# A change to a kernel

A Trainium2 kernel in raw Bass. Each change is traced through the code before it is run; then its result is given, and at the end why.

## The inputs

From the reference program:

~~~python
D_MODEL = 1024
BATCH = 1
SEQ = 1024
DEPTH = 2
CTX_LEN = 256
GRID_W = 64
N_MIXERS = 2
NA_HEADS = 16
NA_HEAD_DIM = D_MODEL // NA_HEADS
NA_WIN_ROWS = 8
NA_WIN_COLS = 16
DIFF_HEADS = 8
DIFF_HEAD_DIM = D_MODEL // (2 * DIFF_HEADS)
ROPE_THETA = 10000.0
Q_BLOCK = 128
N_EXPERTS = 16
N_GROUPS = 4
EXPERTS_PER_GROUP = N_EXPERTS // N_GROUPS
TOP_K = 2
D_EXPERT = 1024
N_MOD = 6
NORM_EPS = 1e-6
N_NA_LAYERS = (DEPTH + 1) // 2
N_DIFF_LAYERS = DEPTH // 2
kernel_name = "hybrid_natten_diffattn_grouped_moe_dit"
_drawn_inputs = setup_inputs
def setup_inputs(seed: int = 0) -> dict:
    key = jax.random.key(seed)
    ks = jax.random.split(key, 19)
    d = D_MODEL
    inv = d ** -0.5
    def normal(k, shape, std):
        return jax.random.normal(k, shape, jnp.float32) * std
    return {
        "x": normal(ks[0], (BATCH, SEQ, d), 1.0),
        "c": normal(ks[1], (BATCH, d), 1.0),
        "ctx": normal(ks[2], (BATCH, CTX_LEN, d), 1.0),
        "c_ctx": normal(ks[3], (d,), 1.0),
        "mod_w": normal(ks[4], (DEPTH, d, N_MOD * d), 0.5 * inv),
        "mod_b": normal(ks[5], (DEPTH, N_MOD * d), 0.02),
        "norm_mix": 1.0 + normal(ks[6], (DEPTH, d), 0.02),
        "norm_ffn": 1.0 + normal(ks[7], (DEPTH, d), 0.02),
        "w_qkv": normal(ks[8], (DEPTH, d, 3 * d), inv),
        "w_o": normal(ks[9], (DEPTH, d, d), inv),
        "na_rpb": normal(ks[10], (N_NA_LAYERS, NA_HEADS, 2 * NA_WIN_ROWS - 1, 2 * NA_WIN_COLS - 1), 0.1),
        "diff_lambda": normal(ks[11], (N_DIFF_LAYERS, 4, DIFF_HEAD_DIM), 0.1),
        "diff_subln": 1.0 + normal(ks[12], (N_DIFF_LAYERS, 2 * DIFF_HEAD_DIM), 0.02),
        "router_w": normal(ks[13], (d, N_EXPERTS), inv),
        "router_b": normal(ks[14], (N_EXPERTS,), 0.01),
        "expert_w_gate": normal(ks[15], (DEPTH, N_EXPERTS, d, D_EXPERT), inv),
        "expert_w_up": normal(ks[16], (DEPTH, N_EXPERTS, d, D_EXPERT), inv),
        "expert_w_down": normal(ks[17], (DEPTH, N_EXPERTS, D_EXPERT, d), D_EXPERT ** -0.5),
        "final_norm": 1.0 + normal(ks[18], (d,), 0.02),
    }
def setup_inputs(seed=0):
    import zlib
    import numpy as np
    out = dict(_drawn_inputs(seed))
    spreads = {}
    factors = {'norm_mix': 3.398, 'na_rpb': 4.908, 'diff_subln': 8.0, 'final_norm': 2.908}
    for name, (base, spread) in spreads.items():
        noise = np.random.default_rng([zlib.crc32(name.encode()), seed]).standard_normal(out[name].shape)
        drawn = base * np.exp(spread * noise) if base else spread * noise
        out[name] = jnp.asarray(drawn.astype(out[name].dtype))
    for name, factor in factors.items():
        out[name] = (out[name] * factor).astype(out[name].dtype)
    return out
~~~

## The kernel

This version passes the check below. Parts that the changes do not touch are left out, as marked.

~~~python
import math
from contextlib import ExitStack
from dataclasses import dataclass
import concourse.bass as bass
import numpy as np
from concourse import mybir
F32 = mybir.dt.float32
I32 = mybir.dt.int32
ACT = mybir.ActivationFunctionType
ALU = mybir.AluOpType
AX = mybir.AxisListType
P = 128
D = 1024
KD = D // P
SEQ, CTX = 1024, 256
LT, CT = SEQ // P, CTX // P
NT = LT + CT
NTOK = SEQ + CTX
GRID_W = 64
HALF = 512
NMOD = 6
NE, NG, EPG = 16, 4, 4
# ... lines 23 to 27 left out
WIN_ROWS, WIN_COLS = 8, 16
# ... lines 29 to 41 left out
BEHIND = FIXED - FIRST[1]
# ... lines 43 to 48 left out
ROOM_MAX = max(max(r) for r in ROOMS)
ROOM0 = max(r[0] for r in ITEMS)
LAM_INIT = 0.8 - 0.6 * math.exp(-0.3 * (2 - 1))
C_ID, C_TRI, C_ONE, C_PERM = 0, 128, 256, 384
C_EDGE = 512
C_INT = C_EDGE + P
C_P4 = C_INT + NEAR
C_P16 = C_P4 + NG
C_THR = C_P16 + NE
C_IOTA = C_THR + 16
C_HALF = C_IOTA + 64
C_KEY = C_HALF + 16
# ... lines 61 to 63 left out
C_ALL = C_RANK + 2 * NE
def shape_constants():
# ... lines 66 to 75 left out
    c[:, C_EDGE:C_INT] = np.repeat(np.where(rows, 0, NEG), BLOCK_W, axis=1)
    m = np.arange(3 * BLOCK_W)
    cols = (m[None] >= qc[:, None]) & (m[None] < qc[:, None] + WIN_COLS)
    both = rows[:, None, :, None] & cols.reshape(P, 3, 1, BLOCK_W)
    c[:, C_INT:C_P4] = np.where(both, 0, NEG).reshape(P, -1)
# ... lines 81 to 107 left out
class Steps:
    def __init__(self, eng, sem, base=0):
        self.eng, self.sem, self.base, self.n = eng, sem, base, 0
    def then(self, ins):
        ins.then_inc(self.sem, 1)
        self.n += 1
        self.eng.wait_ge(self.sem, self.base + self.n)
# ... lines 115 to 122 left out
def build(nc, a):
    out = a["out"]
    dram = lambda name, shape, dt=F32: nc.dram_tensor(name, shape, dt, kind="Internal").ap()
    mods = dram("mods", [2, 2, NMOD * D])
# ... lines 127 to 131 left out
    top = ExitStack()
# ... lines 133 to 136 left out
    def sb(c, name, shape, dt=F32):
        return c.enter_context(nc.sbuf_tensor(unique(name), shape, dt))
    stage_sems = []
    software = {"x_gathered", *(f"y_in{n}" for n in range(LT))}
    def sem(c, name):
        handle = nc.alloc_semaphore(name=unique(name))
        if name not in software:
            stage_sems.append(handle)
        return handle
    with top:
        con = sb(top, "con", [P, C_ALL])
        rows = sb(top, "rows", [P, 4, D])
        ss = sb(top, "ss", [P, NT])
        std = sb(top, "std", [P, NT])
        rstd = sb(top, "rstd", [P, NT])
# ... lines 152 to 155 left out
        bank = lambda n, c0=0, c1=HALF: ps[:, n * HALF + c0:n * HALF + c1]
        ident = con[:, C_ID:C_ID + P]
        router_bias = con[:, C_EDGE:C_EDGE + NE]
        part_sum = con[:, C_EDGE + NE:C_EDGE + 2 * NE]
# ... lines 160 to 162 left out
        QUART = 32
        UNIT = 4 * HALF
        cq = sb(top, "c_columns", [P, KD, QUART])
        def unit_rows(eng, tile, l, u, done, store):
            for q in range(4):
                flat = slice(u * UNIT + q * HALF, u * UNIT + (q + 1) * HALF)
                part = tile[q * QUART:q * QUART + 2, :]
                if store:
                    eng.dma_start(mods[l, :, flat], part).then_inc(done, 16)
                else:
                    eng.dma_start(part, a["mod_b"][l, flat].partition_broadcast(2)).then_inc(done, 16)
        def unit_norm(eng, tile, l, u, done):
            src = a["norm_mix" if u == 0 else "norm_ffn"][l]
            for h in range(2):
                q = h + (2 if u == 0 else 0)
                eng.dma_start(tile[q * QUART:q * QUART + 2, :], src[h * HALF:(h + 1) * HALF].partition_broadcast(2)).then_inc(done, 16)
        def modulation():
            with ExitStack() as c:
                cc = sb(c, "cc", [P, 2, KD])
                W = sb(c, "mod_pieces", [P, 4, 2, UNIT])
                acc = sb(c, "mod_rows", [P, HALF])
                gn = sb(c, "mod_norm", [P, HALF])
                s_c, s_b, s_gn, s_con = (sem(c, n) for n in ("c_in", "bias_in", "mod_norm_in", "con_in"))
                w_in = [sem(c, f"modw_in{n}") for n in range(4)]
                s_cz, s_act, s_mm, s_add, s_rows, s_bc = (sem(c, n) for n in (
# ... lines 188 to 190 left out
                def _(sp):
# ... lines 192 to 194 left out
                    for n in range(4):
                        sp.dma_start(W[:, n], src[:, 2 * n:2 * n + 2, 0:UNIT]).then_inc(w_in[n], 16)
                @block.scalar
                def _(act):
                    act.dma_start(con[:, :], a["consts"]).then_inc(s_con, 16)
# ... lines 200 to 225 left out
                def _(dve):
# ... lines 227 to 237 left out
                    nc.vector.scalar_tensor_tensor(out=v, in0=v, scalar=1.0, in1=gn[2 * QUART:P, :], op0=ALU.add, op1=ALU.mult).then_inc(s_rows, 1)
# ... lines 239 to 251 left out
        def mix_norm(l, source, hT, wq, w_in):
            T = NT
            with ExitStack() as c:
                junk = sb(c, "junk", [P, D])
                diag = sb(c, "rstd_diagonal", [P, 2, P])
                s_ss, s_rstd, s_sc, s_x, s_tr, s_eva, s_evd = (sem(c, n) for n in (
                    "ss_done", "rstd_done", "h_scaled", "x_added", "h_transposed", "hT_low", "hT_high"))
                if source is None:
                    loads = X_LOADS
                    s_toep = sem(c, "toep_out")
                else:
                    YR = 5
                    y = sb(c, "y_pair", [P, YR, 2, D])
                    s_c = sem(c, "y_sum")
                    s_in = [sem(c, f"y_in{n}") for n in range(YR)]
                block = c.enter_context(nc.Block())
                col = lambda t: slice(t * P, (t + 1) * P)
                tbank = lambda t: 3 + 2 * (t % 2)
# ... lines 270 to 276 left out
                def _(sp):
                    if source == "combine":
                        sp.wait_ge(s_ss, 2)
# ... lines 280 to 288 left out
                def _(pe):
# ... lines 290 to 293 left out
                    def scaled_columns(t):
                        pe.wait_ge(s_sc, t + 1)
                        if t >= 2:
                            emptied(t - 1)
                        for k in range(KD):
                            m = nc.tensor.matmul(bank(tbank(t) + k // 4, (k % 4) * P, (k % 4 + 1) * P), x[:, t, k * P:(k + 1) * P], diag[:, t % 2, :],
                                                 start=True, stop=True)
                            if k % 4 == 3:
                                m.then_inc(s_tr, 1)
                    for u in step_range:
                        if at(u, L_TR):
                            scaled_columns(u - L_TR)
                        if u in (8, 9, 12, 13):
# ... lines 307 to 310 left out
                            project_chunk(bank(EARLY_BANK[n]), hT, wq, *EARLY[n])
                @block.scalar
                def _(act):
                    for u in step_range:
                        if at(u, L_SQ):
                            t = u - L_SQ
                            if t:
                                act.wait_ge(s_ss, t)
                            if source is None:
                                for n, (t0, t1) in enumerate(loads):
                                    if t == t0:
                                        act.wait_ge(s_xin[n], 16 * (t1 - t0))
                            else:
                                act.wait_ge(s_x, t + 1)
                            nc.scalar.activation(junk[:, :], x[:, t, :], ACT.Square, accum_out=ss[:, t:t + 1]).then_inc(s_ss, 1)
                        if at(u, L_EV):
                            t = u - L_EV
                            act.wait_ge(s_tr, 2 * t + 1)
                            for b in range(on_act(t)):
                                if b:
                                    act.wait_ge(s_tr, 2 * t + 2)
                                for k in range(4 * b, 4 * b + 4):
                                    m = nc.scalar.activation(hT[:, k, col(t)], bank(tbank(t) + b, (k % 4) * P, (k % 4 + 1) * P), ACT.Identity,
# ... lines 334 to 336 left out
                def _(dve):
                    for u in step_range:
                        if source == "combine" and at(u, 0):
# ... lines 340 to 343 left out
                            nc.vector.tensor_tensor(x[:, u, :], x[:, u, :], y0, ALU.add).then_inc(s_x, 1)
                        if at(u, L_SC):
                            t = u - L_SC
                            if t >= 2:
                                dve.wait_ge(s_tr, 2 * (t - 2) + 2)
                            dve.wait_ge(s_rstd, 2 * t + 2)
                            nc.vector.tensor_scalar(diag[:, t % 2, :], ident, rstd[:, t:t + 1], None, ALU.mult).then_inc(s_sc, 1)
                        if at(u, L_EV) and on_act(u - L_EV) == 1:
                            t = u - L_EV
                            dve.wait_ge(s_tr, 2 * t + 2)
                            for k in range(4, KD):
                                m = nc.vector.tensor_scalar(hT[:, k, col(t)], bank(tbank(t) + 1, (k % 4) * P, (k % 4 + 1) * P),
# ... lines 356 to 358 left out
                def _(pool):
                    def gather(t):
                        if t >= YR:
                            pool.wait_ge(s_x, t - YR + 1)
# ... lines 363 to 367 left out
                    for u in step_range:
                        if at(u, L_RS):
                            t = u - L_RS
                            pool.wait_ge(s_ss, t + 1)
                            nc.gpsimd.tensor_scalar(std[:, t:t + 1], ss[:, t:t + 1], 1.0 / D, EPS, ALU.mult, ALU.add).then_inc(s_rstd, 1)
                            pool.wait_ge(s_rstd, 2 * t + 1)
# ... lines 374 to 389 stand in the diff
                free = wq[:, :, :, :].rearrange("p j k n -> p (j k n)")
                t2 = free[:, 0:HK * HALF].rearrange("p (k n) -> p k n", n=HALF)
                u = free[:, HK * HALF:HK * HALF + HALF]
# ... lines 393 to 397 left out
                o_s = [wo[:, h * HK:(h + 1) * HK, D + n * P:D + (n + 1) * P] for h in range(2) for n in range(2)]
                s_rows, s_y, s_g, s_x, s_ss, s_rstd, s_sc, s_h, s_tr, s_eva, s_evd, s_rt, s_lp, s_rw, s_ps = (sem(c, n) for n in (
# ... lines 400 to 405 stand in the diff
                col = lambda t: slice((t % 2) * P, (t % 2 + 1) * P)
                tbank = lambda t: 3 + 2 * (t % 2)
                scale_row = lambda t: ab[:, 2 * (t >= LT), :]
                shift_row = lambda t: ab[:, 2 * (t >= LT) + 1, :]
# ... lines 410 to 413 left out
                def _(sp):
                    for v in range(streams):
                        for n, r in enumerate((4, 3)):
                            sp.dma_start(ab[:, 2 * v + n, :], mods[l, v, r * D:(r + 1) * D].partition_broadcast(P)).then_inc(s_rows, 16)
                    for n in range(2):
# ... lines 419 to 426 stand in the diff
                @block.tensor
                def _(pe):
# ... lines 429 to 432 left out
                    def step(p, i):
                        n = 7 * p + i
                        A, B = 2 * p, 2 * p + 1
                        if i == 0:
                            if p:
                                pe.wait_ge(s_c, 7 * p - 3)
                            product(n, branch(A, 0), w11)
                        elif i == 1:
                            if p:
                                pe.wait_ge(s_c, 7 * p - 1)
                            product(n, branch(A, 1), w21)
# ... lines 444 to 459 left out
                            product(n, o_s[2], t3)
                        else:
# ... lines 462 to 514 stand in the diff
                        act.wait_ge(s_rt, t + 1)
                        nc.scalar.activation(logit_parts[:, t % 2, :], bank(7, 2 * P, 3 * P), ACT.Copy).then_inc(s_lp, 1)
                    def take_low(t):
                        act.wait_ge(s_tr, 2 * t + 1)
                        if t >= 2:
                            act.wait_ge(s_rt, t - 1)
                        nc.scalar.activation(hT[:, 0:4, col(t)], bank(tbank(t)).rearrange("p (k n) -> p k n", n=P), ACT.Copy).then_inc(s_eva, 1)
                    def square(t):
# ... lines 523 to 529 stand in the diff
                        if p:
                            act.wait_ge(s_c, 7 * p)
                        nc.scalar.activation(u, bank(7 * p % 3), ACT.Copy).then_inc(s_tk, 1)
                        if p:
                            square(B)
                            take_low(A)
                            take_parts(A)
# ... lines 537 to 548 stand in the diff
                    v = nc.vector
                    def out_sum(p, n):
                        A, B = 2 * p, 2 * p + 1
# ... lines 552 to 555 left out
                        if n == 0:
                            m = v.tensor_tensor(o_s[0], branch(B, 0), branch(B, 1), ALU.add)
                        elif n == 1:
                            m = v.tensor_tensor(o_s[1], o_s[0], branch(A, 0), ALU.subtract)
                        elif n == 2:
                            m = v.tensor_tensor(o_s[3], branch(A, 1), o_s[1], ALU.subtract)
                        else:
                            m = v.tensor_tensor(o_s[2], branch(A, 0), branch(B, 0), ALU.subtract)
                        m.then_inc(s_os, 1)
                    def free_gated(p, n):
                        if p:
                            dve.wait_ge(s_x, 4 * (p - 1) + n + 1)
# ... lines 568 to 573 left out
                    def take_high(t):
                        dve.wait_ge(s_tr, 2 * t + 2)
                        if t >= 2:
                            dve.wait_ge(s_rt, t - 1)
# ... lines 578 to 590 stand in the diff
                    dve.wait_ge(wo_in, 16 * (4 + streams))
                    v.tensor_tensor(t3, w22, w12, ALU.subtract).then_inc(s_wt, 1)
                    dve.wait_ge(s_wt, 1)
# ... lines 594 to 598 left out
                    out_sum(0, 3)
                    dve.wait_ge(s_wt, 3)
                    v.tensor_tensor(t4, w21, t2, ALU.subtract).then_inc(s_wt, 1)
# ... lines 602 to 608 stand in the diff
                        free_gated(p, 0)
                        summed(p, 1, tmp[:, 0, :], u)
                        gated(p, 0, 1, low)
                        summed(p, 2, u, u)
                        dve.wait_ge(s_c, 7 * p + 2)
                        summed(p, 3, w, u)
                        if more:
# ... lines 616 to 621 stand in the diff
                        summed(p, 4, tmp[:, 1, :], w)
                        gated(p, 1, 4, high)
                        if more:
# ... lines 625 to 631 left out
                        else:
                            scaled(A)
# ... lines 634 to 636 left out
                        gated(p, 3, 7, low)
                        if more:
                            scaled(A)
# ... lines 640 to 651 stand in the diff
                        t, side = ((2 * p, low), (2 * p, high), (2 * p + 1, high), (2 * p + 1, low))[n]
                        pool.wait_ge(s_g, 4 * p + n + 1)
                        xs = x[:, t, side]
                        nc.gpsimd.tensor_tensor(xs, xs, tmp[:, n, :], ALU.add).then_inc(s_x, 1)
                    def root(t):
                        pool.wait_ge(s_ss, t + 1)
                        nc.gpsimd.tensor_scalar(std[:, t:t + 1], ss[:, t:t + 1], 1.0 / D, EPS, ALU.mult, ALU.add).then_inc(s_rstd, 1)
# ... lines 659 to 683 stand in the diff
                sp.dma_start(hT[:, k:k + 2, 0:D], wo[:, k:k + 2, :]).then_inc(wo_in, 16)
            for v in range(2 if l == 0 else 1):
                sp.dma_start(rows[:, 3 - v, :], mods[l, v, 2 * D:3 * D].partition_broadcast(P)).then_inc(wo_in, 16)
        def neighbourhood(hT, oT, wo_in, wq, w_in):
            with ExitStack() as c:
# ... lines 689 to 709 left out
                scaled = [n for n, (l, u) in enumerate(UNITS) if u != 1]
                h_in = [sem(c, f"mod_half_in{n}") for n in range(RING)]
                s_mb = [sem(c, f"mod_bias_in{n}") for n in range(2)]
                s_mgn = [sem(c, f"mod_norm_rows_in{n}") for n in range(2)]
                s_half, s_part, s_unit, s_mo = (sem(c, n) for n in (
                    "mod_half_used", "mod_piece_added", "mod_unit_scaled", "mod_rows_out"))
                s_z, s_cleared = sem(c, "zeros_set"), sem(c, "slots_cleared")
                s_mm, s_qk, s_v, s_S, s_pre, s_max, s_exp, s_rl, s_nm, s_T, s_pT, s_o, s_oT, s_raw, s_tab = (
                    sem(c, n) for n in ("na_projected", "na_qk_taken", "na_v_taken", "na_scores", "na_biased",
# ... lines 719 to 721 left out
                s_T4, s_sw, s_S4, s_pr, s_ta, s_td, s_vm, s_xb = (sem(c, n) for n in (
# ... lines 723 to 761 left out
                def _(sp):
                    def load_bias(g):
                        if g:
                            sp.wait_ge(s_tab, 4 * g + 1)
                        for h in range(2):
                            for j in range(3):
                                src = bass.AP(toep.tensor, toep.offset + j * BLOCK_W * 16 * DROWS * BLOCK_W + (g * 2 + h) * DROWS * BLOCK_W,
                                              [[BLOCK_W, GRID_H], [16 * DROWS * BLOCK_W, BLOCK_W], [1, P]])
                                sp.dma_start(raw[:, h, j * P:(j + 1) * P], src).then_inc(s_raw, 16)
# ... lines 771 to 821 left out
                    for g in late:
                        for j in range(3):
                            load_weights(g, j)
                        for n in range(g - late[0], CLEARS, len(late)):
                            m = min(16, rest.shape[1] - 16 * n)
                            sp.dma_start(rest[:, 16 * n:16 * n + m, :], zeros.unsqueeze(1).to_broadcast([P, m, HALF])).then_inc(s_cleared, 16)
# ... lines 828 to 838 left out
                def _(pool):
# ... lines 840 to 845 left out
                    def tables(g, first):
                        pool.wait_ge(s_raw, (g + 1) * 96)
# ... lines 848 to 851 left out
                        for h in range(2):
                            nc.gpsimd.tensor_tensor(v(tb[:, h, T_INT:T_INT + NEAR]), back(h), v(con[:, C_INT:C_P4]), ALU.add).then_inc(s_tab, 1)
# ... lines 854 to 1161 left out
                def _(act):
# ... lines 1163 to 1168 left out
                    def exps(g, i):
                        w = len(near_keys(order[i])) * P
                        act.wait_ge(s_max, g * NS + i + 1)
                        for h in range(2):
                            nc.scalar.activation(pb[:, i % 2, h, 0:w], pb[:, i % 2, h, 0:w], ACT.Exp, bias=nmx[:, h:h + 1],
                                                 accum_out=ls[:, h:h + 1]).then_inc(s_exp, 1)
# ... lines 1175 to 1221 left out
        def differential(hT, oT, wo_in, wq, w_in):
            with ExitStack() as c:
# ... lines 1224 to 1277 left out
                cols = lambda r: slice(chunks[r][1], chunks[r][1] + HALF)
# ... lines 1279 to 1330 left out
                def _(pe):
# ... lines 1332 to 1405 left out
                    def group(g, par, first=False, last=False):
                        for t in range(LT):
                            final = last and t == LT - 1
# ... lines 1409 to 1484 left out
                def _(act):
# ... lines 1486 to 1497 left out
                    def exps(g, t):
                        act.wait_ge(s_max, g * LT + t + 1)
                        for m in range(2):
                            nc.scalar.activation(maps(g, t)[m], maps(g, t)[m], ACT.Exp, bias=nmx[:, t % 2, m:m + 1],
                                                 accum_out=ls[:, t % 2, m:m + 1]).then_inc(s_exp, 1)
# ... lines 1503 to 1547 left out
                def _(dve):
                    dve.sem_inc(s_v, NV - (NM - NQK))
                    dve.wait_ge(s_lin, 48)
                    for n in range(2):
                        nc.vector.tensor_tensor_reduce(out=lamt[:, n, :], in0=lam[:, 2 * n, :], in1=lam[:, 2 * n + 1, :],
                                                       scale=1.0, scalar=0.0, op0=ALU.mult, op1=ALU.add,
                                                       accum_out=lams[:, n:n + 1]).then_inc(s_lam, 1)
# ... lines 1555 to 1583 left out
                    def maxima(g, t, which=(0, 1, 2)):
                        at = (g * LT + t) * NC
                        for n in which:
                            c0, w = pieces[n]
                            for m in range(2):
# ... lines 1589 to 1591 left out
                                nc.vector.tensor_tensor_reduce(out=maps(g, t)[m][:, c0:c0 + w], in0=S(m, n, ahead_of(g, t)), in1=zero[:, 0:1].to_broadcast([P, w]),
                                                               scale=1.0, scalar=NEG, op0=ALU.add, op1=ALU.max,
                                                               accum_out=mx[:, t % 2, m, n:n + 1]).then_inc(s_pre, 1)
# ... lines 1595 to 1671 left out
        def experts(l, ring, p_in, token, gate, xg, s_xg):
# ... lines 1673 to 1686 left out
            final = lambda j: isinstance(j, Behind) and j.k == BEHIND - 2
# ... lines 1688 to 1713 left out
            with ExitStack() as c:
# ... lines 1715 to 1721 left out
                s_ix, s_own, s_part, s_xt, s_xT, s_gu, s_sg, s_a, s_y, s_yT, s_yt, s_yr, s_st, s_go = (sem(c, n) for n in (
# ... lines 1723 to 1753 left out
                W = T * NE
# ... lines 1755 to 1761 left out
                sc, sel, msel, oh1, oh2, ohs, cum, pos, t16 = (r(n, W) for n in (
# ... lines 1763 to 1782 left out
                s_sig, s_ch, s_cnt, s_pos, s_tok, s_inv, s_idx, s_inv0, s_idx0, s_twice = (sem(c, n) for n in (
# ... lines 1784 to 1796 left out
                def _(dve):
# ... lines 1798 to 1818 left out
                    def first_of_max(dst, src, n, prio):
                        vv = lambda z: z[:, 0:T * n].rearrange("p (t e) -> p t e", e=n)
# ... lines 1821 to 1966 left out
                    def gated(j, h, b, r0, r1):
                        r = r1 - r0
                        src = bank(4 + h if by_rows(j) else rowb[b])[0:r, :]
                        cols = slice(h * HALF, (h + 1) * HALF)
# ... lines 1971 to 2051 left out
                    def last_item(z):
# ... lines 2053 to 2067 left out
                        def gated_rows(h):
                            dve.wait_ge(s_st, OLD_ST + stored(z))
                            dve.wait_ge(s_y, z * 8 + 4 * h + 12)
                            cols = slice(h * HALF, (h + 1) * HALF)
# ... lines 2072 to 2097 left out
                        for h in range(2):
                            cols = slice(h * HALF, (h + 1) * HALF)
# ... lines 2100 to 2288 left out
                def _(pe):
# ... lines 2290 to 2368 left out
                    def middle_item(j):
# ... lines 2370 to 2384 left out
                        def hidden_of(n):
# ... lines 2386 to 2389 left out
                            nc.tensor.transpose(hidq(n), prodq(n), ident).then_inc(s_ht, 1)
# ... lines 2391 to 2416 left out
                    def behind_transposes():
                        pe.wait_ge(s_xb, 16 * len(rows_of(ITEMS[l][F])))
                        for r in range(4):
                            pe.wait_ge(s_xT, turned(F) + r + 1)
                            for b, (r0, r1) in enumerate(rows_of(ITEMS[l][F])):
                                for k in (2 * r, 2 * r + 1):
                                    o = (k % 2) * 256
                                    m = nc.tensor.transpose(xtb(r)[:, o + r0:o + r1], xg[0:r1 - r0, 1 + b, k * P:(k + 1) * P],
                                                            ident[0:r1 - r0, 0:r1 - r0])
                            m.then_inc(s_bx, 1)
                    def last_along():
                        pe.wait_ge(s_zc, 3)
                        nc.tensor.matmul(bank(2, 0, P), at_z[:, 0:1].to_broadcast([P, P]), ident, start=True, stop=True).then_inc(s_id, 1)
# ... lines 2430 to 2453 left out
                    def item(j):
# ... lines 2455 to 2460 left out
                        for b in range(FB):
# ... lines 2462 to 2472 left out
                            if isinstance(j, int) and j == 0:
                                if b == 3:
                                    inverted()
                                elif b == 5 and l == 1:
                                    pe.wait_ge(s_ch, CH_GATE[0])
                                    for h in range(2):
                                        nc.tensor.matmul(TWICE[h * NARROW:(h + 1) * NARROW, :], ident[:, 0:NARROW], gate[:, 0, :], start=True, stop=True)
                                    for q in range(4):
                                        m = nc.tensor.matmul(FOURFOLD[quarter(q), :], ident[:, NARROW:MIDDLE], gate[:, 0, :], start=True, stop=True)
# ... lines 2482 to 2487 left out
                        def back(d):
# ... lines 2489 to 2496 left out
                            for b, (r0, r1) in enumerate(blocks(j)):
                                m = nc.tensor.transpose(bank(rowb[b], o, o + P)[0:r1 - r0], yT[:, d % 2, r0:r1], ident)
# ... lines 2499 to 2503 left out
                        if final(j):
                            last_along()
                        if by_rows(j):
# ... lines 2507 to 2512 left out
                            if final(j):
# ... lines 2514 to 2531 left out
                    if l == 1:
                        for k in range(BEHIND - 1):
                            item(Behind(n, k))
# ... lines 2535 to 2541 stand in the diff
                        for n in range(2):
                            act.wait_ge(s_gu, j * 8 + 4 * n + 12)
                            nc.scalar.activation(sg[:, n, 0:2 * P], bank(2 * n, 0, 2 * P), ACT.Silu).then_inc(s_sg, 4)
                        act.wait_ge(s_yr, j * 2 + 2)
                        for h in range(2):
                            act.dma_start(ys[bass.ds(slot(j), NARROW), h * HALF:(h + 1) * HALF],
                                          yr[h * NARROW:(h + 1) * NARROW, 0, 0:HALF]).then_inc(s_st, 16)
                    def middle_item(j):
# ... lines 2550 to 2563 left out
                        for h in range(2):
                            act.dma_start(ys[bass.ds(slot(j), NARROW), h * HALF:(h + 1) * HALF],
                                          yr[h * NARROW:(h + 1) * NARROW, 0, 0:HALF]).then_inc(s_st, 16)
                        for q in range(4):
                            act.dma_start(ys[bass.ds(slot(j) + NARROW, QUART), q * 2 * P:(q + 1) * 2 * P],
                                          yr[quarter(q), 1, 0:2 * P]).then_inc(s_st, 16)
                    def item(j):
# ... lines 2571 to 2582 left out
                        for b, (r0, r1) in enumerate(blocks(j)):
                            act.dma_start(ys[bass.ds(slot(j) + r0, r1 - r0), :], yr[0:r1 - r0, b, :]).then_inc(s_st, 16)
# ... lines 2585 to 2596 left out
                    if l == 1:
# ... lines 2598 to 2603 left out
                        def square(t):
                            act.wait_ge(s_x, t + 1)
                            nc.scalar.activation(pair[t][1], x[:, t, :], ACT.Square, accum_out=ss[:, t:t + 1]).then_inc(s_ss, 1)
                        for b in range(6):
                            silu(b)
                        for t in range(LT):
                            if t + 6 < FB:
                                silu(t + 6)
                            square(t)
                        act.wait_ge(s_zz, 2)
                        nc.scalar.activation(zjunk, zrow, ACT.Square, accum_out=ss[:, LT:LT + 1]).then_inc(s_zss, 1)
                    act.wait_ge(s_st, OLD_ST + stored(end))
# ... lines 2616 to 2618 left out
        s_xin = [sem(top, f"x_in{n}") for n in range(len(X_LOADS))]
# ... lines 2620 to 2626 left out
        for l in range(2):
            with ExitStack() as c:
                hT = sb(c, "hT", [P, KD, NTOK])
                wq = sb(c, "w_group", [P, 3, KD, P])
                w_in = [sem(c, f"w_group_in{n}") for n in range(3)]
                mix_norm(l, "combine" if l else None, hT, wq, w_in)
                oT = sb(c, "oT", [P, KD * NTOK])
                wo_in = sem(c, "wo_in")
                (neighbourhood if l == 0 else differential)(hT, oT, wo_in, wq, w_in)
                rw = sb(c, "router_w", [P, KD, 2 * NE])
                ffn_norm(l, rw, oT, hT, wo_in, wq)
            with ExitStack() as c:
                ring = sb(c, "expert_ring", [P, 6, KD, HALF])
                p_in = [sem(c, f"piece_in{n}") for n in range(6)]
# ... lines 2641 to 2643 left out
                s_xg = sem(c, "x_gathered")
# ... lines 2645 to 2671 left out
~~~

## The check

Each version is built for the chip and then run in the instruction-level simulator with its race detector on. The run must end, and the outputs must be finite and agree with the reference within bounds. A version can fail by a data race, a semaphore race, a deadlock, NaN or inf, wrong values, a read of memory that it has not written, or a refusal by the build. The simulator fills memory that was never written with NaN and refuses most reads of bytes that still belong to an earlier tile.

## Change 1, to the kernel above

~~~diff
--- before.py
+++ after.py
@@ -374,16 +374,20 @@
                             nc.gpsimd.tensor_tensor(rstd[:, t:t + 1], std[:, t:t + 1], con[:, C_HALF:C_HALF + 1], ALU.pow).then_inc(s_rstd, 1)
                         if source == "combine" and 4 <= u + 3 < T and u:
                             gather(u + 3)
+        logits = con[:, C_INT:C_INT + 10 * NE]
         def ffn_norm(l, rw, oT, wo, wo_in, wq):
             T = TILES[l]
             PAIRS = T // 2
             HK = KD // 2
             streams = 2 if T > LT else 1
             with ExitStack() as c:
-                junk = sb(c, "junk", [P, D])
+                junk = sb(c, "junk", [P, 1])
                 hr = sb(c, "hr", [P, 2, D])
                 hT = sb(c, "h_tile_T", [P, KD, 2 * P])
-                logit_parts = con[:, C_INT:C_INT + 2 * P].rearrange("p (i n) -> p i n", n=P)
+                logit_parts = sb(c, "logit_parts", [P, 2, P])
+                rx = sb(c, "router_scaled", [P, streams, KD, 2 * NE])
+                const = con[:, C_INT + 10 * NE:C_INT + 12 * NE].rearrange("p (v e) -> p v e", e=NE)
+                cols = con[:, C_INT + 12 * NE:C_INT + 14 * NE].rearrange("p (v n k) -> p v n k", v=2, n=2)
                 ab = sb(c, "norm_rows", [P, 4, D])
                 tmp = sb(c, "gated", [P, 4, HALF])
                 t4 = sb(c, "wo_sum", [P, HK, HALF])[:, :, :]
@@ -400,6 +404,8 @@
                     "rows_in", "y_ready", "branch_gated", "x_added", "ss_done", "rstd_done", "h_scaled", "h_ready", "h_transposed",
                     "hT_low", "hT_high", "routed", "router_parts_taken", "router_in", "part_sum_set"))
                 s_wt, s_os, s_tk, s_c = (sem(c, n) for n in ("wo_sums_set", "out_sums_set", "product_taken", "blocks_summed"))
+                s_col, s_cp, s_cc, s_raw, s_lg = (sem(c, n) for n in (
+                    "norm_columns_in", "router_const_summed", "router_const_set", "raw_logits", "logits_set"))
                 s_st = [sem(c, f"h_stored{n}") for n in range(2)]
                 block = c.enter_context(nc.Block())
                 LAST = T - 1
@@ -419,8 +425,11 @@
                         sp.dma_start(rw[:, :, n * NE:(n + 1) * NE], a["router_w"].rearrange("(k p) e -> p k e", p=P)).then_inc(s_rw, 16)
                     if l == 0:
                         sp.dma_start(router_bias, a["router_b"].partition_broadcast(P)).then_inc(s_rw, 16)
+                    for v in range(streams):
+                        for n, r in enumerate((4, 3)):
+                            sp.dma_start(cols[:, v, n, :], mods[l, v, r * D:(r + 1) * D].rearrange("(k p) -> p k", p=P), allow_slow_non_contiguous=True).then_inc(s_col, 16)
                     for t in range(T):
-                        sp.wait_ge(s_h, t + 2 if t == LAST else t + 1)
+                        sp.wait_ge(s_h, t + 1)
                         sp.dma_start(h_dram[t * P:(t + 1) * P, :], hr[:, t % 2, :]).then_inc(s_st[t % 2], 16)
                     for n in range(2):
                         sp.wait_ge(s_st[n], 16 * len(range(n, T, 2)))
@@ -462,53 +471,65 @@
                             pe.wait_ge(s_c, 7 * p + 3)
                             pe.wait_ge(s_wt, 4)
                             product(n, branch(B, 1), t4)
+                    def router_const():
+                        pe.wait_ge(s_rw, 48 if l == 0 else 32)
+                        pe.wait_ge(s_col, 32 * streams)
+                        for v in range(streams):
+                            for k in range(KD):
+                                m = nc.tensor.matmul(bank(7, 3 * P + v * NE, 3 * P + (v + 1) * NE), cols[:, v, 1, k:k + 1].to_broadcast([P, P]), rw[:, k, 0:NE],
+                                                     start=k == 0, stop=k == KD - 1)
+                        m.then_inc(s_cp, 1)
                     def transposes(t):
-                        pe.wait_ge(s_h, t + 2 if t == LAST else t + 1)
+                        pe.wait_ge(s_x, 2 * t + 2)
                         if t >= 2:
                             pe.wait_ge(s_eva, t - 1)
                             pe.wait_ge(s_evd, t - 1)
                         for k in range(KD):
-                            m = nc.tensor.transpose(bank(tbank(t) + k // 4, (k % 4) * P, (k % 4 + 1) * P), hr[:, t % 2, k * P:(k + 1) * P], ident)
+                            m = nc.tensor.transpose(bank(tbank(t) + k // 4, (k % 4) * P, (k % 4 + 1) * P), x[:, t, k * P:(k + 1) * P], ident)
                             if k % 4 == 3:
                                 m.then_inc(s_tr, 1)
                     def route(t):
                         if t == 0:
-                            pe.wait_ge(s_rw, 48 if l == 0 else 32)
+                            pe.wait_ge(s_cc, 1 + streams)
+                        else:
+                            pe.wait_ge(s_lg, t)
                         pe.wait_ge(s_eva, t + 1)
                         pe.wait_ge(s_evd, t + 1)
                         for k in range(KD):
                             q = k % 4
-                            m = nc.tensor.matmul(bank(7, 2 * P, 3 * P)[q * QUART:(q + 1) * QUART, :], rw[:, k, :], hT[:, k, col(t)],
+                            m = nc.tensor.matmul(bank(7, 2 * P, 3 * P)[q * QUART:(q + 1) * QUART, :], rx[:, int(t >= LT), k, :], hT[:, k, col(t)],
                                                  start=k < 4, stop=k >= 4)
                         m.then_inc(s_rt, 1)
-                    def logits(t):
+                    def raw_logits(t):
                         if l == 0 and t == 0:
                             pe.wait_ge(s_ps, 1)
                         pe.wait_ge(s_lp, t + 1)
-                        nc.tensor.matmul(bank(7, t * NE, (t + 1) * NE), logit_parts[:, t % 2, :], part_sum, start=True, stop=True)
+                        nc.tensor.matmul(bank(7, t * NE, (t + 1) * NE), logit_parts[:, t % 2, :], part_sum, start=True, stop=True).then_inc(s_raw, 1)
                     pe.wait_ge(wo_in, 16 * (4 + streams))
                     for p in range(PAIRS):
                         for i in range(7):
                             step(p, i)
                             if p:
                                 A, B = 2 * p - 2, 2 * p - 1
-                                if i == 1:
+                                if i == 0 and p == 1:
+                                    router_const()
+                                elif i == 1:
                                     transposes(A)
                                 elif i == 2:
                                     route(A)
                                 elif i == 3:
-                                    logits(A)
+                                    raw_logits(A)
                                     transposes(B)
                                 elif i == 4:
                                     route(B)
                                 elif i == 5:
-                                    logits(B)
+                                    raw_logits(B)
                     transposes(LAST - 1)
                     route(LAST - 1)
+                    raw_logits(LAST - 1)
                     transposes(LAST)
-                    logits(LAST - 1)
                     route(LAST)
-                    logits(LAST)
+                    raw_logits(LAST)
                 @block.scalar
                 def _(act):
                     def take_parts(t):
@@ -523,7 +544,9 @@
                         if t:
                             act.wait_ge(s_ss, t)
                         act.wait_ge(s_x, 2 * t + 2)
-                        nc.scalar.activation(junk[:, :], x[:, t, :], ACT.Square, accum_out=ss[:, t:t + 1]).then_inc(s_ss, 1)
+                        if t >= 2:
+                            act.wait_ge(s_st[t % 2], 16 * (t // 2))
+                        nc.scalar.activation(hr[:, t % 2, :], x[:, t, :], ACT.Square, accum_out=ss[:, t:t + 1]).then_inc(s_ss, 1)
                     for p in range(PAIRS):
                         A, B = 2 * p - 2, 2 * p - 1
                         act.wait_ge(s_y, 7 * p + 1)
@@ -537,12 +560,12 @@
                             take_low(B)
                             take_parts(B)
                         square(2 * p)
-                    square(LAST)
-                    act.wait_ge(s_ss, T)
-                    nc.scalar.activation(junk[:, 0:1], ss[:, LAST:T], ACT.Sigmoid)
                     take_low(LAST - 1)
                     take_parts(LAST - 1)
+                    square(LAST)
                     take_low(LAST)
+                    act.wait_ge(s_ss, T)
+                    nc.scalar.activation(junk[:, :], ss[:, LAST:T], ACT.Sigmoid)
                     take_parts(LAST)
                 @block.vector
                 def _(dve):
@@ -578,13 +601,20 @@
                         nc.vector.tensor_copy(hT[:, 4:8, col(t)], bank(tbank(t) + 1).rearrange("p (k n) -> p k n", n=P)).then_inc(s_evd, 1)
                     def scaled(t):
                         if t >= 2:
-                            dve.wait_ge(s_tr, 2 * (t - 2) + 2)
                             dve.wait_ge(s_st[t % 2], 16 * (t // 2))
                         if t == 0:
                             dve.wait_ge(s_rows, 32 * streams)
                         dve.wait_ge(s_rstd, 2 * t + 2)
                         nc.vector.scalar_tensor_tensor(out=hr[:, t % 2, :], in0=x[:, t, :], scalar=rstd[:, t:t + 1], in1=scale_row(t),
                                                        op0=ALU.mult, op1=ALU.mult).then_inc(s_sc, 1)
+                    def take_logits(t):
+                        dve.wait_ge(s_raw, t + 1)
+                        dve.wait_ge(s_rstd, 2 * t + 2)
+                        v.scalar_tensor_tensor(out=logits[:, t * NE:(t + 1) * NE], in0=bank(7, t * NE, (t + 1) * NE), scalar=rstd[:, t:t + 1],
+                                               in1=const[:, int(t >= LT), :], op0=ALU.mult, op1=ALU.add).then_inc(s_lg, 1)
+                    def shifted(t):
+                        dve.wait_ge(s_sc, t + 1)
+                        v.tensor_tensor(hr[:, t % 2, :], hr[:, t % 2, :], shift_row(t), ALU.add).then_inc(s_h, 1)
                     if l == 0:
                         nc.vector.tensor_reduce(part_sum, ident.rearrange("p (q r) -> p r q", r=QUART)[:, 0:NE, :], AX.X, ALU.add).then_inc(s_ps, 1)
                     out_sum(0, 0)
@@ -602,7 +632,14 @@
                     for p in range(PAIRS):
                         A, B = 2 * p, 2 * p + 1
                         more = p + 1 < PAIRS
+                        if p == 1:
+                            dve.wait_ge(s_cp, 1)
+                            v.tensor_copy(const[:, 0:streams, :], bank(7, 3 * P, 3 * P + streams * NE).rearrange("p (v e) -> p v e", e=NE)).then_inc(s_cc, 1)
+                            for n in range(streams):
+                                v.tensor_tensor(rx[:, n], rw[:, :, :], cols[:, n, 0, :].unsqueeze(2).to_broadcast([P, KD, 2 * NE]), ALU.mult).then_inc(s_cc, 1)
                         if p:
+                            if p > 1:
+                                take_logits(A - 3)
                             take_high(A - 2)
                             scaled(A - 1)
                         dve.wait_ge(s_tk, p + 1)
@@ -616,6 +653,7 @@
                             out_sum(p + 1, 0)
                             out_sum(p + 1, 1)
                         if p:
+                            take_logits(A - 2)
                             take_high(A - 1)
                         dve.wait_ge(s_c, 7 * p + 3)
                         free_gated(p, 1)
@@ -640,12 +678,14 @@
                     dve.wait_ge(s_g, 2 * T)
                     xs = x[:, LAST, 0:HALF]
                     nc.vector.tensor_tensor(xs, xs, tmp[:, 3, :], ALU.add).then_inc(s_x, 1)
+                    take_logits(LAST - 2)
                     take_high(LAST - 1)
+                    shifted(LAST - 1)
+                    take_logits(LAST - 1)
+                    take_high(LAST)
                     scaled(LAST)
-                    dve.wait_ge(s_sc, T)
-                    vv = hr[:, LAST % 2, HALF:D]
-                    nc.vector.tensor_tensor(vv, vv, shift_row(LAST)[:, HALF:D], ALU.add).then_inc(s_h, 1)
-                    take_high(LAST)
+                    shifted(LAST)
+                    take_logits(LAST)
                 @block.gpsimd
                 def _(pool):
                     def added(p, n):
@@ -659,25 +699,22 @@
                         pool.wait_ge(s_rstd, 2 * t + 1)
                         nc.gpsimd.tensor_tensor(rstd[:, t:t + 1], std[:, t:t + 1], con[:, C_HALF:C_HALF + 1], ALU.pow).then_inc(s_rstd, 1)
                     def shifted(t):
-                        w = HALF if t == LAST else D
                         if t == 0:
                             pool.wait_ge(s_rows, 32 * streams)
                         pool.wait_ge(s_sc, t + 1)
-                        vv = hr[:, t % 2, 0:w]
-                        nc.gpsimd.tensor_tensor(vv, vv, shift_row(t)[:, 0:w], ALU.add).then_inc(s_h, 1)
+                        nc.gpsimd.tensor_tensor(hr[:, t % 2, :], hr[:, t % 2, :], shift_row(t), ALU.add).then_inc(s_h, 1)
                     for p in range(PAIRS):
                         final = p == PAIRS - 1
                         added(p, 0)
                         added(p, 1)
                         root(2 * p)
                         added(p, 2)
-                        if final:
-                            shifted(2 * p)
-                        else:
+                        if not final:
                             added(p, 3)
                             shifted(2 * p)
                         root(2 * p + 1)
-                        shifted(2 * p + 1)
+                        if not final:
+                            shifted(2 * p + 1)
         def load_output_weights(sp, l, hT, wo_in):
             wo = a["w_o"][l].rearrange("(k p) n -> p k n", p=P)
             for k in range(0, KD, 2):
@@ -2535,7 +2572,7 @@
                         last_item(Behind(n, BEHIND - 1))
                 @block.scalar
                 def _(act):
-                    nc.scalar.activation(sc[:, :], bank(7, 0, W), ACT.Sigmoid).then_inc(s_sig, 1)
+                    nc.scalar.activation(sc[:, :], logits[:, 0:W], ACT.Sigmoid).then_inc(s_sig, 1)
                     if OLD:
                         act.sem_inc(s_st, OLD_ST)
                     def narrow_item(j):
~~~

### Trace

1. Hunks, in order.
- `logits` becomes a view of `con` at C_INT, 10*NE = 160 columns. `junk` shrinks to [P,1]. `logit_parts` becomes its own tensor, and `rx` is new. `const` takes C_INT+160..192 and `cols` takes C_INT+192..224.
- Five semaphores are added: s_col, s_cp, s_cc, s_raw, s_lg.
- SP adds the `cols` loads, and its store wait becomes `t + 1`.
- PE adds `router_const` (bank 7, columns 384..416). Transposes read `x`, `route` uses `rx`, and `raw_logits` increments s_raw.
- ACT squares into `hr`, and its tail is reordered.
- DVE adds `take_logits` and `shifted`, sets `const` and `rx` at p == 1, and gets a new tail.
- Pool loses both `shifted` calls of the final pair.
- Experts read `logits` from SBUF instead of bank 7.

2. Algebra. The old path routed h = x*rstd*scale + shift. The new one computes rstd * (x · (scale*rw)) + shift · rw. `cols[:, v, 0]` holds row 4, as `scale_row` does, and `cols[:, v, 1]` holds row 3, the shift. `router_const` uses n = 1 and `rx` uses n = 0. Feature k*P+p sits at partition p, column k in both `cols` and `rw`. The stream index `int(t >= LT)` matches that of `scale_row`. The rstd scalar is per token, and tokens are the partitions of the logits. The values are equal up to fp32 rounding.

3. Shapes and space. `cols` is 2*2*8 = 32 columns, and the carved range is 2*NE = 32. The carving ends at C_INT+224, while the earlier `logit_parts` already used 256 columns there. In layer 0, `junk` frees 4096 bytes; `logit_parts` takes 1024, `rx` takes 2*8*32*4 = 2048, and the new `junk` is tiny. The total falls. The `cols` source has a stride of 128 elements in its last dim, slow but flagged as allowed.

4. Are `cols` and `rw` ready when used? Two `cols` loads per stream give 32*streams, and PE waits `s_col, 32 * streams`. It also waits s_rw 48 in layer 0 (two copies plus the bias) and 32 in layer 1. DVE reads both only after `dve.wait_ge(s_cp, 1)`, which the last constant matmul raises after those waits. Both orders are carried through PE.

5. Bank 7, first use. PE at p = 1, i = 0 runs eight matmuls per stream into 384+16v. The `start` of v = 1 clears bits only, and v = 0 is already complete. The data stays. DVE copies after s_cp. PE's next bank 7 write is `route(0)`, behind `s_cc, 1 + streams` (one copy plus `streams` products). That separates the engines and also orders `rx` before use.

6. Bank 7, steady state. `route(t)` waits s_lg >= t, so DVE has finished `take_logits(t-1)`. ACT `take_parts(t)` waits s_rt t+1. `raw_logits(t)` waits s_lp t+1, and `take_logits(t)` waits s_raw t+1. The chain per tile is PE, ACT, PE, DVE, PE, with each link a wait. ACT's read for t+1 follows s_rt t+2, which follows s_lg t+1, so ACT and DVE never meet in the bank. `route`'s accumulation pairs k and k+4 in one quadrant, with no other start between them.

7. Is `const` visible to `take_logits(0)` on the same DVE queue? The Trainium skill's Vector page says program order alone does not protect a same-engine read after write. Here s_raw 1 follows `route(0)`, which waited s_cc, so the copy had completed. `logits` ends at column 160 where `const` begins, so later writes do not touch it.

8. Does the DVE head at p = 1 block? It waits s_cp, so PE must do step(1,0), which waits s_c 4. Iteration 0 on DVE has finished by then and raised s_c past that. Product 7 goes to bank 1, whose earlier user, product 4, was summed in iteration 0. The body of `product` is left out, but the i == 0 wait is met.

9. Middle trip, p = 2. DVE does take_logits(1), take_high(2), scaled(3), later take_logits(2), take_high(3). PE issued raw_logits(1) at p = 1, i = 5. At p = 2 it does transposes(2), route(2) (s_lg >= 2, given by take_logits(1)), raw_logits(2), transposes(3), route(3) (s_lg >= 3, given by take_logits(2)). `take_logits(2)` stands where DVE already needed PE's i == 3 work for take_high(3). No instruction waits on something behind itself.

10. `hr` as scratch for the square. square(t) for t >= 2 waits `s_st[t % 2]` >= 16*(t//2). At t = 2 that is 16, the store of tile 0; at t = 9 it is 64, the stores of 1, 3, 5, 7. scaled(t) overwrites only after s_rstd 2t+2, which Pool raises after s_ss t+1. The dropped s_tr wait protected PE's read of `hr`, and PE now reads `x`. Could square(2) wait in a circle? It needs store 0, from Pool's shifted(0), from DVE's scaled(0) at the end of iteration 0; none of these needs square(2).

11. Is `x` final when transposed? Wait s_x 2t+2 covers additions n = 0,1 for an even tile and 2,3 for an odd one. In the final pair DVE adds n = 3. Could its increment stand in for Pool's n = 1? DVE has already run scaled(LAST-1), which needs root(LAST-1), behind added(p, 1). For LAST the wait is 2T, needing every increment.

12. s_h in layer 0 (T = 10, LAST = 9). Pool raises it for tiles 0..7, and DVE for 8 and 9. SP waits 8 for tile 7: could DVE's increment for tile 8 meet it? scaled(8) waits for root(8), issued on Pool after shifted(7). ScalarE, VectorE and GpSimdE queues are strict FIFO by the Trainium skill's PSUM page. Its GPSIMD page warns that Q7 cores are not barriered between instructions, but each core finishes its share of shifted(7) before its share of root(8), and completion requires all eight. The increment of tile 7 therefore precedes DVE's.

13. Tail by hand. DVE: add, take_logits(7), take_high(8), shifted(8), take_logits(8), take_high(9), scaled(9), shifted(9), take_logits(9). PE: transposes(8), route(8), raw_logits(8), transposes(9), route(9), raw_logits(9). ACT: take_low(8), take_parts(8), square(9), take_low(9), sigmoid, take_parts(9). route(8) needs s_lg 8 and both evictions, all present. square(9) needs s_x 20 and store 7, and scaled(9) needs root(9). route(9) needs s_lg 9 from take_logits(8), issued earlier. `shifted` waits s_sc t+1 before rereading `hr`. The tail drains.

14. Operands. `take_logits` has one PSUM input, SBUF `const` and an SBUF scalar, all starting at partition 0. The constant's stationary operand is a broadcast column in fp32, its output 16 columns in one bank. Pool touches no PSUM. PE writes stay in PSUM.

15. Experts. ACT's sigmoid reads `logits[:, 0:W]`, with W = T*NE = 160 or 128, all written by take_logits 0..LAST before the stage ends. The C_INT mask was last needed by the neighbourhood tables of layer 0. Left-out experts lines could write `con` there or read bank 7 again; no printed line does. Whether the semaphore pool holds five more is also out of view.

16. Weighing: no fault was found. The riskiest new access is DVE's bank 7 read in `take_logits`, beside PE's next `route`; `pe.wait_ge(s_lg, t)` closes it. Next is ACT's square into `hr`, closed by the s_st wait. The forecast is a pass, with doubt left for the unseen lines.

Verdict before the run: it passes the check (chance of passing: 85 in 100).

### Result

The version passed the check. It also gave the right result on a Trainium2 chip.

## Why change 1 passed

A near version was refused by the build:

~~~text
AssertionError: ran out of SBUF while allocating tensor wo_sum (dt.float32[128, 4, 512]); need 8192B, have 6528B (base=222816, top=229344)
  line 2705, in kernel: build(nc, args)
  line 2673, in build: ffn_norm(l, rw, oT, hT, wo_in, wq)
  line 394, in ffn_norm: t4 = sb(c, "wo_sum", [P, HK, HALF])[:, :, :]
  line 139, in sb: return c.enter_context(nc.sbuf_tensor(unique(name), shape, dt))
~~~

From that version to this one:

~~~diff
--- before.py
+++ after.py
@@ -53,5 +53,4 @@
 C_EDGE = 512
 C_INT = C_EDGE + P
-C_LOG = C_EDGE + 2 * P
 C_P4 = C_INT + NEAR
 C_P16 = C_P4 + NG
@@ -376,5 +375,5 @@
                         if source == "combine" and 4 <= u + 3 < T and u:
                             gather(u + 3)
-        logits = con[:, C_LOG:C_LOG + 10 * NE]
+        logits = con[:, C_INT:C_INT + 10 * NE]
         def ffn_norm(l, rw, oT, wo, wo_in, wq):
             T = TILES[l]
@@ -383,11 +382,11 @@
             streams = 2 if T > LT else 1
             with ExitStack() as c:
-                junk = sb(c, "junk", [P, D])
+                junk = sb(c, "junk", [P, 1])
                 hr = sb(c, "hr", [P, 2, D])
                 hT = sb(c, "h_tile_T", [P, KD, 2 * P])
-                logit_parts = con[:, C_EDGE:C_EDGE + 2 * P].rearrange("p (i n) -> p i n", n=P)
-                const = con[:, C_LOG + 10 * NE:C_LOG + 12 * NE].rearrange("p (v e) -> p v e", e=NE)
-                cols = con[:, C_LOG + 12 * NE:C_LOG + 14 * NE].rearrange("p (v n k) -> p v n k", v=2, n=2)
+                logit_parts = sb(c, "logit_parts", [P, 2, P])
                 rx = sb(c, "router_scaled", [P, streams, KD, 2 * NE])
+                const = con[:, C_INT + 10 * NE:C_INT + 12 * NE].rearrange("p (v e) -> p v e", e=NE)
+                cols = con[:, C_INT + 12 * NE:C_INT + 14 * NE].rearrange("p (v n k) -> p v n k", v=2, n=2)
                 ab = sb(c, "norm_rows", [P, 4, D])
                 tmp = sb(c, "gated", [P, 4, HALF])
@@ -546,5 +545,7 @@
                             act.wait_ge(s_ss, t)
                         act.wait_ge(s_x, 2 * t + 2)
-                        nc.scalar.activation(junk[:, :], x[:, t, :], ACT.Square, accum_out=ss[:, t:t + 1]).then_inc(s_ss, 1)
+                        if t >= 2:
+                            act.wait_ge(s_st[t % 2], 16 * (t // 2))
+                        nc.scalar.activation(hr[:, t % 2, :], x[:, t, :], ACT.Square, accum_out=ss[:, t:t + 1]).then_inc(s_ss, 1)
                     for p in range(PAIRS):
                         A, B = 2 * p - 2, 2 * p - 1
@@ -565,5 +566,5 @@
                     take_low(LAST)
                     act.wait_ge(s_ss, T)
-                    nc.scalar.activation(junk[:, 0:1], ss[:, LAST:T], ACT.Sigmoid)
+                    nc.scalar.activation(junk[:, :], ss[:, LAST:T], ACT.Sigmoid)
                     take_parts(LAST)
                 @block.vector
~~~

The tight place for this change is SBUF when `ffn_norm` allocates. The near version kept `junk = sb(c, "junk", [P, D])`, 4096 B per partition, and added `rx`, 2*8*32*4 = 2048 B in layer 0. The build stopped at `t4`: "need 8192B, have 6528B", 1664 B short.

This version makes `junk` `[P, 1]` and pays 1024 B for its own `logit_parts`. The gain is 4096 - 1024 = 3072 B less the tiny `junk`, so `wo_sum` fits with about 1.4 KB over. The rule, that live tensors must fit the partition, comes from the message.

The saving is legal only because the square's full-width output moved into `hr[:, t % 2, :]`. `act.wait_ge(s_st[t % 2], 16 * (t // 2))` keeps it off a row still being stored (store of tile 0 for t = 2; of 1, 3, 5, 7 for t = 9). `scaled(t)` follows it through `s_ss` and `s_rstd`. PE now transposes `x`, so no PE read of `hr` remains.

The near version's `logit_parts` at `C_EDGE` would also lie over `router_bias` and `part_sum`. The build stopped first, so that is not run. The separate tensor removes the overlap.

Bank 7 is kept in order by the chain `s_rt`, `s_lp`, `s_raw`, `s_lg`.

The trace in hindsight. Steps 3, 6 and 10 decided it: space, bank 7 and the reuse of `hr`. Recounted: layer 0 goes from 4096 B to 4 + 1024 + 2048 = 3076 B, so "The total falls" holds; the carving ends at 160 + 32 + 32 = 224 columns; `s_rw` reaches 48; `s_x` reaches 20; the `s_st` waits are 16 and 64. Step 3 gave no distance to the limit, which cannot be formed from the printed lines. Step 15 rested on left-out experts lines and on the claim that the mask was "last needed" in layer 0, and step 8 partly on the unseen body of `product`. The simulator pass and the right result on the chip settle these doubts for this version.

To carry over. When a change adds an SBUF tensor and pays for it by turning a scratch output onto a live buffer, total the bytes per partition, then check that a wait on the previous store and an order to the next writer guard the reused rows.
